# A change to a kernel

A Trainium2 kernel in raw Bass for eight cores. Each change is traced through the code before it is run; then its result is given, and at the end why.

## The inputs

From the reference program:

~~~python
D_MODEL = 1024
BATCH = 2
SEQ = 8192
DEPTH = 2
N_MIXERS = 2
CONV_WIDTH = 31
POOL_WINDOWS = (2, 4, 8, 16)
N_POOL_GROUPS = len(POOL_WINDOWS)
POOL_GROUP_DIM = D_MODEL // N_POOL_GROUPS
D_FF = ((8 * D_MODEL // 3 + 255) // 256) * 256
N_ADA = 6
EPS = 1e-6
N_CONV_LAYERS = (DEPTH + 1) // 2
N_POOL_LAYERS = DEPTH // 2
def setup_inputs(seed: int = 0) -> dict:
    key = jax.random.key(seed)
    ks = iter(jax.random.split(key, 32))
    D, F = D_MODEL, D_FF
    nrm = lambda shape, s: jax.random.normal(next(ks), shape, jnp.float32) * s
    return {
        "x": nrm((BATCH, SEQ, D), 1.0),
        "c": nrm((BATCH, D), 1.0),
        "ada_w": nrm((DEPTH, D, N_ADA * D), 0.5 * D ** -0.5),
        "ada_b": nrm((DEPTH, N_ADA * D), 0.01),
        "norm_mix_g": 1.0 + nrm((DEPTH, D), 0.02),
        "norm_ffn_g": 1.0 + nrm((DEPTH, D), 0.02),
        "conv_w1": nrm((N_CONV_LAYERS, D, 2 * D), D ** -0.5),
        "conv_b1": nrm((N_CONV_LAYERS, 2 * D), 0.01),
        "conv_wdw": nrm((N_CONV_LAYERS, CONV_WIDTH, D), CONV_WIDTH ** -0.5),
        "conv_bdw": nrm((N_CONV_LAYERS, D), 0.01),
        "conv_ln_g": 1.0 + nrm((N_CONV_LAYERS, D), 0.02),
        "conv_ln_b": nrm((N_CONV_LAYERS, D), 0.01),
        "conv_w2": nrm((N_CONV_LAYERS, D, D), D ** -0.5),
        "conv_b2": nrm((N_CONV_LAYERS, D), 0.01),
        "pool_w": nrm((N_POOL_LAYERS, N_POOL_GROUPS, POOL_GROUP_DIM, POOL_GROUP_DIM), POOL_GROUP_DIM ** -0.5),
        "pool_ls": 1.0 + nrm((N_POOL_LAYERS, D), 0.02),
        "ffn_w_gate": nrm((DEPTH, D, F), D ** -0.5),
        "ffn_w_up": nrm((DEPTH, D, F), D ** -0.5),
        "ffn_w_down": nrm((DEPTH, F, D), F ** -0.5),
        "final_g": 1.0 + nrm((D,), 0.02),
    }
~~~

## The kernel

This version passes the check below. Parts that the changes do not touch are left out, as marked.

~~~python
import numpy as np
import contextlib
import concourse.bass as bass
import concourse.mybir as mybir
from concourse.bass_utils import run_bass_kernel_spmd
F32 = mybir.dt.float32
BF16 = mybir.dt.bfloat16
U8 = mybir.dt.uint8
AF = mybir.ActivationFunctionType
ALU = mybir.AluOpType
DSIZE = {F32: 4, BF16: 2, U8: 1}
D = 1024
NCH = 8
FF = 2816
NFC = 22
KW = 31
TOK = 2048
PH = 8
HB = 6
NB = HB + TOK // PH
NT = NB * PH
TB0 = [0, 54, 106, 158, 210]
TNB = [54, 52, 52, 52, 52]
NTL = len(TB0)
TILES = list(range(NTL))
SKIP = {"a1": 0, "a3": 4, "f0": 4, "pm": 4, "f1": 6, "fin": 6}
NG = 8
NM = 5
TAP = NG * NM
SPLIT = TB0[3]
HALO = NM - 1
PIECES = [(0, 4), (4, 4), (8, 4), (12, 4), (16, 3), (19, 3)]
NP = len(PIECES)
NF = 4
NMAX = PH * max(TNB)
EPS = 1e-6
ADA_BLK = 512
N_ADA_BLK = 6 * D // ADA_BLK
POOL_W = (2, 4, 8, 16)
QB = [12, 13, 13, 13, 13]
BANDC = PH * (13 + 3 * 12 + 3 * 2)
PV = {}
# ... lines 43 to 47 left out
NPV = _o
class Ev:
    def __init__(self, sem, keys, step=1):
        self.sem = sem
        self.at = {k: step * (i + 1) for i, k in enumerate(keys)}
def blocks(k, j):
    lo = SKIP[k] if j == 0 else 0
    return TB0[j] + lo, TNB[j] - lo
def ncols(k, j):
    return PH * blocks(k, j)[1]
def spread(groups, steps):
    out, s = [], 0
    for g in range(groups):
        k = -(-(steps - s) // (groups - g))
        out.append(list(range(s, s + k)))
        s += k
    return out
PE_LEN = {"mods": 5, "bw": 5, "st": 8, "pw1": 16, "conv": 3, "pw2": 8, "g": 8, "u": 8, "dn": 4, "q": 3, "mix": 5}
CHAIN_LEN = {"st": 0, "rt": 32, "rc": 8, "sc": 5, "ln": 7, "q": 9, "mix": 8, "sq": 3, "xb": 3, "y": 4, "mods": 6}
def weave(base, *tracks):
    out = []
    for n, (t, lo, hi) in enumerate([(base, 0, 1)] + list(tracks)):
        w = [(PE_LEN if n == 0 else CHAIN_LEN).get(s[0], 0) for s in t]
        total, at = max(1, sum(w)), 0
        for s, v in zip(t, w):
            out.append((lo + (hi - lo) * (at + (v / 2 if n == 0 else 0)) / total, n, s))
            at += v
    return [s for _, _, s in sorted(out, key=lambda v: v[:2])]
def sq(k, j):
    return [("sq", k, j, c) for c in range(NCH)]
def norm(k, j):
    return [("st", k, j), ("rt", k, j), ("rc", k, j)] + [("sc", k, j, c) for c in range(NCH)]
def lnorm(j):
    return [("st", "a3", j), ("rt", "a3", j), ("rc", "a3", j)] + [("ln", j, c) for c in range(NCH)]
def with_squares(steps, k, j):
    out = []
    for c, s in enumerate(steps):
        out += [s] + ([("sq", k, j, c - 1)] if c else [])
    return out + [("sq", k, j, NCH - 1)]
def ffn_unit(unit, before, k=None):
    dn = [("dn",) + before + (do,) for do in range(NCH)] if before else []
    dn = with_squares(dn, k, before[2]) if k else dn
    if not unit:
        return dn
    out = []
    for fi, share in enumerate(spread(PIECES[unit[1]][1], len(dn))):
        out += [("g",) + unit + (fi,), ("u",) + unit + (fi,)] + [dn[i] for i in share]
    return out
AFTER = 0.25
EARLY = [("pw1", 0, 0), ("pw1", 1, 0)]
def first_order():
# ... lines 99 to 102 left out
    nxt = norm("a1", 1)
    out += sq("a1", 1) + nxt[:3] + [("bw", 1), ("pw1", 2, 0), ("mask", 2)] + nxt[3:7] + [("pw1", 3, 0), ("mask", 3)] + nxt[7:]
    for j in TILES[1:]:
        steps = [("pw1", oc, j) for oc in range(4)]
        if j + 1 < NTL:
            nxt = sq("a1", j + 1) + norm("a1", j + 1)
            out += nxt[:8] + steps[:1] + nxt[8:11] + steps[1:2] + nxt[11:14] + steps[2:3] + nxt[14:17] + steps[3:] + nxt[17:]
        else:
            for oc in range(4):
                out += steps[oc:oc + 1] + [("cm", oc // 2, 2 * (oc % 2) + q) for q in range(2)]
    base = [(oc, j) for oc in (4, 5) for j in TILES]
    base += [(oc, j) for js in (TILES[:3], TILES[3:]) for oc in (6, 7) for j in js]
    after = {i: [] for i in range(len(base))}
    for c, at in enumerate(((1, 2), (3, 4), (5, 6), (8, 9), (10, 11), (13, 14), (16, 16), (18, 18))):
        if c in (6, 7):
            after[at[0] - 1].append(("halo", c))
        for g in range(NG):
            after[at[g // 4]].append(("conv", c, g, 0))
    for c, at in ((2, 3), (3, 5), (4, 7), (5, 10), (6, 12), (7, 15)):
        for q in range(4):
            after[at + q // 2].append(("cm", c, q))
    for i in range(4, 9):
        after[1 + 4 * (i - 4)] += [("mods", i), ("ada", i + 1)]
    after[5].append(("der", 0, "gm"))
    for i, t in enumerate([("xb", j, c) for j in TILES for c in range(NCH)]):
        after[8 + i // 4].append(t)
    for i, (oc, j) in enumerate(base):
        out += [("bw", oc // 2)] if j == 0 and oc % 2 == 0 else []
        out += [("pw1", oc, j)] + ([("mask", oc)] if j == 0 else []) + after[i]
        if i >= 17:
            out += sq("a3", 0)[2 * (i - 17):2 * (i - 16)]
    out += [("conv", 6, g, 1) for g in range(NG)] + sq("a3", 0)[6:] + lnorm(0)[:2]
    return out + [("conv", 7, g, 1) for g in range(NG)]
def order():
    out = first_order()
    out += [("mods", 9), ("der", 0, "ffn"), ("ada", 10), ("w2", 1), ("wt", 0, 0), ("wt", 0, 1)]
    before = None
    for k in range(NTL + 3):
        tracks = []
        if 2 <= k < NTL + 2:
            tracks += [(norm("f0", k - 2)[:2], AFTER, AFTER), (norm("f0", k - 2)[2:], AFTER + 0.1, AFTER + 0.5)]
        if k < NTL:
            tracks.append((lnorm(k) if k else lnorm(0)[2:], 0.3 if k > 1 else 0, 0.95))
        if k + 1 < NTL:
            tracks.append((sq("a3", k + 1), 0.6, 1))
        if k in (1, 3):
            n = 10 + k // 2
            out += [("mods", n), ("ada", n + 1)] + ([("der", 0, "gf")] if k == 3 else [])
        if k == NTL + 1:
            tracks.append(([("wt", 0, 2)], 0, 1))
        pw2 = with_squares([("pw2", k - 1, do) for do in range(NCH)], "f0", k - 1) if 1 <= k <= NTL else []
        u = []
        for p in range(2 if k >= 3 else 0):
# ... lines 156 to 163 left out
        _, p, j = unit
# ... lines 165 to 177 left out
        before = unit
    units = [(0, NP - 1, 0), (0, NP - 2, 3), (0, NP - 1, 1), (0, NP - 2, 4)] + [(0, NP - 1, j) for j in (2, 3, 4)]
    units += [(1, 0, j) for j in TILES]
    at = {u[2]: i for i, u in enumerate(units) if u[:2] == (0, NP - 1)}
# ... lines 182 to 201 left out
        before = unit
# ... lines 203 to 218 left out
def build_nc():
    nc = bass.Bass("TRN2", target_bir_lowering=False)
    x_d = nc.dram_tensor("x", [128, NCH, NT], F32, kind="ExternalInput").ap()
    pv_d = nc.dram_tensor("pv", [128, NPV], F32, kind="ExternalInput").ap()
    adaw_d = nc.dram_tensor("adaw", [2, N_ADA_BLK, 128, NCH * ADA_BLK], F32, kind="ExternalInput").ap()
    w1_d = nc.dram_tensor("w1", [4, 128, NCH * 512], F32, kind="ExternalInput").ap()
    wv_d = nc.dram_tensor("wv", [128, NCH * TAP * PH], F32, kind="ExternalInput").ap()
    w2_d = nc.dram_tensor("w2", [128, NCH * D], F32, kind="ExternalInput").ap()
    wg_d = nc.dram_tensor("wg", [2, 128, NCH * FF], F32, kind="ExternalInput").ap()
    wu_d = nc.dram_tensor("wu", [2, 128, NCH * FF], F32, kind="ExternalInput").ap()
    wd_d = nc.dram_tensor("wd", [2, 128, NFC * D], F32, kind="ExternalInput").ap()
    pw_d = nc.dram_tensor("pw", [128, 4 * 2 * 256], F32, kind="ExternalInput").ap()
    band_d = nc.dram_tensor("band", [128, 4 * BANDC], F32, kind="ExternalInput").ap()
    y_d = nc.dram_tensor("y", [128, NCH, TOK], F32, kind="ExternalOutput").ap()
    with contextlib.ExitStack() as st:
        SB_BYTES = 212480
        sb = st.enter_context(nc.sbuf_tensor("sb", [128, SB_BYTES], U8))
        ps = st.enter_context(nc.psum_tensor("ps", [128, 4096], F32))
        cur = [0]
        def carve(nbytes):
            a = cur[0]
            cur[0] = a + (nbytes + 63) // 64 * 64
            assert cur[0] <= SB_BYTES, ("SBUF overflow", cur[0])
            return a
        def view(off, shape, dt):
            n = int(np.prod(shape)) * DSIZE[dt]
            a = sb[:, off:off + n].bitcast(dt)
            if len(shape) == 2:
                a = a.rearrange("p (a b) -> p a b", a=shape[0])
            elif len(shape) == 3:
                a = a.rearrange("p (a b c) -> p a b c", a=shape[0], b=shape[1])
            return a
        def cols(buf, n):
            return buf[:, :n].rearrange("p (s b) -> p s b", s=PH)
        X = view(carve(NCH * NT * 4), [NCH, NT], F32)
        UV_off = carve(NCH * NT * 2)
        UV = view(UV_off, [NCH, PH, NB], BF16)
        PVS = view(carve(NPV * 4), [NPV], F32)
        MOD = view(carve(2 * 48 * 4), [2, 48], F32)
        DER = view(carve(2 * 6 * 8 * 4), [2, 6, 8], F32)
        CACT = view(carve(8 * 2), [8], BF16)
        CSIL = view(carve(8 * 4), [8], F32)
        SHB = view(carve(8 * 2), [8], BF16)
        B1E = view(carve(16 * 4), [16], F32)
        EQ = view(carve(16 * 2), [16], BF16)
        ONESD = view(carve(128 * 2), [128], BF16)
        EPSB = view(carve(4), [1], F32)
        RS = [view(carve(NMAX * 4), [NMAX], F32) for _ in range(2)]
        TB = [view(carve(NMAX * 4), [NMAX], F32) for _ in range(2)]
        SG = [view(carve(NMAX * 4), [NMAX], F32) for _ in range(2)]
        SLOT = 3 * NCH * NF * 128 * 2
        SQ_BYTES = NCH * 416 * 2
        HA_off = carve(NCH * NT * 2)
        HA = view(HA_off, [NCH, NT], BF16)
        SQF = view(HA_off + SLOT, [NCH, 416], BF16)
        MEAN = view(HA_off + SLOT + SQ_BYTES, [416], F32)
# ... lines 275 to 278 left out
        SQA = view(R_off + NCH * D * 2, [NCH, 416], BF16)
        CM_off = R_off + NCH * D * 2
        CM = [view(CM_off + i * TAP * 256, [TAP, 16, PH], BF16) for i in range(2)]
        UP_off = CM_off + 2 * TAP * 256
        UP = [view(UP_off + i * NG * NB * 2, [NG, NB], BF16) for i in range(3)]
        UPB = [view(UP_off + 2 * NG * NB * 2 + i * NG * (HALO + NB - SPLIT) * 2, [NG, HALO + NB - SPLIT], BF16) for i in range(2)]
# ... lines 285 to 293 left out
        PW = view(P_off, [4, 2, 256], BF16)
        BAND = view(P_off + 4096, [4, BANDC], BF16)
        Q = [view(P_off + 4096 + 3520 + i * D * 2, [D], BF16) for i in range(5)]
        SQP = view(P_off + 4096 + 3520 + 5 * D * 2, [NCH, 416], BF16)
        assert 4 * BANDC * 2 <= 3520 and 4096 + 3520 + 5 * D * 2 + SQ_BYTES <= SLOT
        ADA_off = carve(NCH * ADA_BLK * 2)
        ADA = view(ADA_off, [NCH, ADA_BLK], BF16)
        ADA4 = [view(o, [NCH, ADA_BLK], BF16) for o in (UV_off + 4 * NT * 2, ADA_off, HA_off, HA_off + NCH * ADA_BLK * 2)]
        HM = view(ADA_off, [NCH, 416], BF16)
        Z_off = carve(2 * NF * 416 * 2)
        Z = [view(Z_off + i * NF * 416 * 2, [NF, 416], BF16) for i in range(2)]
        WV = view(Z_off, [NCH * TAP, PH], BF16)
        SQZ = view(Z_off, [NCH, 416], BF16)
        PSB = [ps[:, b * 512:(b + 1) * 512] for b in range(8)]
        def pv(name, i=0, n=1):
            return PVS[:, PV[name] + i: PV[name] + i + n]
        def mod_vec(L, v):
            return MOD[:, L, v * 8:(v + 1) * 8]
        def xv(k, j, c):
            t = X[:, c, PH * TB0[j]:PH * (TB0[j] + TNB[j])].rearrange("p (s b) -> p s b", s=PH)
            return t[:, :, TNB[j] - blocks(k, j)[1]:]
        def uv(k, j, c):
            b0, nb = blocks(k, j)
            return UV[:, c, :, b0:b0 + nb]
        ALL = order()
        def of(*kinds):
            return [s for s in ALL if s[0] in kinds]
        PAIR = of("pw1", "g")
        PAIR_I = {s: i for i, s in enumerate(PAIR)}
        OUT = of("conv", "pw2", "dn", "mix")
        BANKED = [t for s in ALL if s[0] in ("mods", "bw", "st", "q", "conv", "pw2", "dn", "mix")
                  for t in ([s, ("var",) + s[1:]] if s[:2] == ("st", "a3") else [s])]
        BANKED_I = {s: i for i, s in enumerate(BANKED)}
        TBS = [s for s in of("sc", "ln") if s[1] != "a1"]
        TBS_I = {s: i for i, s in enumerate(TBS)}
        STS = of("st")
        UNITS = []
        for s in of("g"):
            if s[1:4] not in UNITS:
                UNITS.append(s[1:4])
        UNIT_I = {u: i for i, u in enumerate(UNITS)}
        RING = [(L, p) for L in (0, 1) for p in range(NP)]
        RING_SLOT = [0, 1, 2, 0, 1, 2, 1, 2, 0, 1, 2, 0]
        def sem(name):
            return st.enter_context(nc.semaphore(name))
# ... lines 339 to 341 left out
        d_ada = sem("d_ada")
        d_wv = sem("d_wv")
        d_w1 = [sem("d_w1_%d" % i) for i in range(4)]
        d_w2 = [sem("d_w2_%d" % i) for i in range(2)]
        d_pw = sem("d_pw")
        d_up = [sem("d_up%d" % i) for i in range(3)]
        d_v = [sem("d_v%d" % i) for i in range(3)]
        d_rg = [[sem("d_r%s%d" % (k, i)) for i in range(3)] for k in "gud"]
        d_y = sem("d_y")
        pe_mod = Ev(sem("pe_mod"), of("mods"))
        pe_bw = Ev(sem("pe_bw"), of("bw"))
        pe_stat = Ev(sem("pe_stat"), STS)
        pe_pw1 = Ev(sem("pe_pw1"), of("pw1"))
        pe_g = Ev(sem("pe_g"), of("g"))
        pe_u = Ev(sem("pe_u"), of("u"))
# ... lines 357 to 375 left out
        dve_tb = Ev(sem("dve_tb"), TBS)
        dve_u = Ev(sem("dve_u"), of("pw1"))
        dve_mask = Ev(sem("dve_mask"), of("mask"))
        dve_halo = Ev(sem("dve_halo"), of("halo"))
# ... lines 380 to 383 left out
        def slot_of(L, p):
            return RING_SLOT[RING.index((L, p))]
        def ring_need(L, p):
            return 16 * RING_SLOT[:RING.index((L, p)) + 1].count(slot_of(L, p))
        def sq_buf(k, j):
            if (k, j) == ("a3", 0):
                return SQZ
            return {"a1": SQ1, "a3": SQA, "pm": SQP}.get(k, SQF)
        def up_need(c, h):
            return 16 * NG * (c // 3 + 1 + h)
        def conv_part(c, h):
            if c < 6:
                return UP[c % 3], 0, HALO, NB
            return (UPB[c - 6], SPLIT - HALO, SPLIT, NB) if h else (UP[c % 3], 0, HALO, SPLIT)
        def rs_buf(k):
            return RS[1] if k in ("a3", "pm") else RS[0]
        def last_use(k, j):
            return {"a3": ("ln", j, NCH - 1), "fin": ("y", j, NCH - 1)}.get(k, ("sc", k, j, NCH - 1))
        def b1_col(oc, gate):
            return B1E[:, 4 * (oc // 2) + 2 * gate + oc % 2:][:, :1]
        def pair_banks(s):
            i = PAIR_I[("g",) + s[1:] if s[0] == "u" else s] % 2
            return PSB[2 + 2 * i], PSB[3 + 2 * i]
        def bank_of(s):
            return PSB[(0, 1, 6, 7)[BANKED_I[s] % 4]]
        def part(j, i):
            if i < 0:
                return 0, PH * 2, Q[0]
            return (PH * 2 if j == 0 else 0) + i * PH * QB[j], PH * QB[j], Q[(1 + 4 * j + i) % 5]
        def band_own(j, i, g, lo=0):
            rows = PH * QB[j]
            o = 0 if j else PH * 13 + PH * 12 * (0 if i else 1 + lo)
            return BAND[:rows, g, o:o + rows]
        def band_past(j, i, g):
            o = PH * (13 + 3 * 12) + 16 * (2 if (j, i) == (0, 0) else 1 if j == 0 or (j, i) == (1, 0) else 0)
            return BAND[:part(*past(j, i))[1], g, o:o + 16]
        def past(j, i):
            return (j, i - 1) if i or j == 0 else (j - 1, 3)
        with nc.Block() as block:
            @block.sync
            def _(e):
                def up_load(c, h=0):
                    part = c >= 6
                    e.wait_ge(dve_u.sem, dve_u.at["pw1", c, 2 if part and h == 0 else NTL - 1])
                    e.wait_ge(dve_mask.sem, dve_mask.at["mask", c])
                    if c == 0:
                        e.wait_ge(pe_stat.sem, pe_stat.at["st", "a1", NTL - 1])
                    if c >= 3 and h == 0:
                        e.wait_ge(d_v[c % 3], 16 * NG * (c // 3))
                    if h:
                        e.wait_ge(d_v[5 % 3], up_need(5, 0))
                    lo, hi = (SPLIT, NB) if h else (0, SPLIT if part else NB)
                    buf, b0, _, _ = conv_part(c, h)
                    for g in range(NG):
                        e.dma_start(out=buf[:, g, lo - b0:hi - b0],
                                    in_=UV[16 * g:16 * (g + 1), c, :, lo:hi]).then_inc(d_up[c % 3], 16)
                def v_store(c, h=0):
                    buf, b0, lo, hi = conv_part(c, h)
                    for g in range(NG):
                        e.wait_ge(act_v.sem, act_v.at["conv", c, g, h])
                        if g == 0:
                            e.wait_ge(d_up[c % 3], up_need(c, h))
                        e.dma_start(out=UV[16 * g:16 * (g + 1), c, :, lo:hi], in_=buf[:, g, lo - b0:hi - b0]).then_inc(d_v[c % 3], 16)
                e.dma_start(out=PVS, in_=pv_d).then_inc(d_pv, 16)
                for j in TILES:
                    if j == 1:
                        e.wait_ge(d_ada4[0], 16)
                    if j == 2:
                        e.wait_ge(d_x[1], 16)
                    a, b = PH * TB0[j], PH * (TB0[j] + TNB[j])
                    e.dma_start(out=X[:, :, a:b], in_=x_d[:, :, a:b]).then_inc(d_x[j], 16)
                up_load(0)
                for c in range(1, NCH):
                    up_load(c)
                    v_store(c - 1)
                up_load(6, 1)
                v_store(7)
                up_load(7, 1)
                v_store(6, 1)
                v_store(7, 1)
                for j in TILES:
                    b0, nb = blocks("fin", j)
                    a = PH * (b0 - HB)
                    if j in (0, NTL - 1):
                        for c in range(NCH):
                            e.wait_ge(dve_y.sem, dve_y.at["y", j, c])
                            e.dma_start(out=y_d[:, c, a:a + PH * nb].rearrange("p (s b) -> p s b", s=PH),
                                        in_=xv("fin", j, c)).then_inc(d_y, 16)
                    else:
                        e.wait_ge(dve_y.sem, dve_y.at["y", j, NCH - 1])
                        e.dma_start(out=y_d[:, :, a:a + PH * nb], in_=X[:, :, PH * b0:PH * (b0 + nb)]).then_inc(d_y, 16)
                e.wait_ge(d_y, 16 * (NTL - 2 + 2 * NCH))
            @block.gpsimd
            def _(e):
                def ada(i):
                    L, b = divmod(i, N_ADA_BLK)
                    src = adaw_d[L, b].rearrange("p (k c) -> p k c", k=NCH)
                    if i < 4:
                        e.dma_start(out=ADA4[i], in_=src).then_inc(d_ada4[i], 16)
                        return
                    if i == 4:
                        e.wait_ge(pe_mod.sem, pe_mod.at["mods", 1])
                    else:
                        e.wait_ge(pe_mod.sem, pe_mod.at["mods", i - 1])
                    e.dma_start(out=ADA, in_=src).then_inc(d_ada, 16)
                def w1(b):
                    if b == 3:
                        e.wait_ge(pe_pw1.sem, pe_pw1.at["pw1", 3, NTL - 1])
                    e.dma_start(out=W1[b], in_=w1_d[b].rearrange("p (k c) -> p k c", k=NCH)).then_inc(d_w1[b], 16)
                def w2(h):
                    e.wait_ge(pe_pw1.sem, pe_pw1.at["pw1", 7 if h else 1, NTL - 1])
                    if h == 1:
                        e.wait_ge(d_v[(NCH - 1) % 3], up_need(NCH - 1, 0))
                    a = NCH // 2
                    e.dma_start(out=W2[:, a * h:a * (h + 1), :],
                                in_=w2_d[:, a * h * D:a * (h + 1) * D].rearrange("p (k c) -> p k c", k=a)).then_inc(d_w2[h], 16)
                def weights(L, p):
                    f0, nf = PIECES[p]
                    r = RING.index((L, p))
                    s = RING_SLOT[r]
                    g, u, d = ring[s]
                    if r == 0:
                        e.wait_ge(pe_pw1.sem, pe_pw1.at["pw1", NCH - 1, NTL - 1])
                    elif r == 1:
                        for c in range(NCH - 3, NCH):
                            e.wait_ge(d_v[c % 3], up_need(c, 1 if c >= 6 else 0))
                        e.wait_ge(pe_out.sem, pe_out.at["conv", NCH - 1, NG - 1, 1])
                    elif r == 2:
                        e.wait_ge(pe_out.sem, pe_out.at["pw2", NTL - 1, NCH - 1])
                        e.wait_ge(pe_stat.sem, pe_stat.at["st", "a3", NTL - 1])
                    elif r == 8:
                        e.wait_ge(pe_out.sem, pe_out.at["mix", NTL - 1, NCH - 1])
                        e.wait_ge(pe_stat.sem, pe_stat.at["st", "pm", NTL - 1])
                    else:
                        prev = max(i for i in range(r) if RING_SLOT[i] == s)
                        e.wait_ge(pe_out.sem, pe_out.at[("dn",) + RING[prev] + (NTL - 1, NCH - 1)])
                    off = NCH * 128 * f0
                    e.dma_start(out=g[:, :, :nf * 128],
# ... lines 522 to 532 left out
                w1(1)
                e.wait_ge(d_x[NTL - 1], 16)
                e.dma_start(out=WV, in_=wv_d.rearrange("p (a r) -> p a r", r=PH)).then_inc(d_wv, 16)
                w1(2)
                ada(4)
                w1(3)
                w2(0)
                for s in ALL:
                    if s[0] == "ada":
                        ada(s[1])
                    elif s[0] == "w2":
                        w2(s[1])
                    elif s[0] == "wt":
                        weights(s[1], s[2])
                    elif s[0] == "pool":
                        e.wait_ge(pe_out.sem, pe_out.at["dn", 0, NP - 3, NTL - 1, NCH - 1])
                        e.dma_start(out=PW, in_=pw_d.rearrange("p (g k c) -> p g k c", g=4, k=2)).then_inc(d_pw, 16)
                        e.dma_start(out=BAND, in_=band_d.rearrange("p (g c) -> p g c", g=4)).then_inc(d_pw, 16)
            @block.tensor
            def _(e):
# ... lines 553 to 572 left out
                def pair_free(s):
                    i = PAIR_I[s]
                    if i >= 2:
                        t = PAIR[i - 2]
                        if t[0] == "pw1":
                            e.wait_ge(dve_u.sem, dve_u.at[t])
                        else:
                            e.wait_ge(dve_z.sem, dve_z.at[("u",) + t[1:]])
# ... lines 581 to 596 left out
                def shift_bias(s):
                    b = s[1]
                    e.wait_ge(d_w1[b], 16)
                    e.wait_ge(dve_der.sem, dve_der.at[0, "sh"])
                    bank_free(s)
                    for jj in range(4):
                        for kc in range(NCH):
                            m = e.matmul(bank_of(s)[:, jj:jj + 1], W1[b][:, kc, jj * 128:(jj + 1) * 128], SHB[:, kc:kc + 1],
                                         start=kc == 0, stop=kc == NCH - 1)
                    m.then_inc(pe_bw.sem, 1)
                def stat(s):
# ... lines 608 to 619 left out
                    m.then_inc(pe_stat.sem, 1)
                def pw1(s):
                    _, oc, j = s
                    n = ncols("a1", j)
                    a = PH * TB0[j]
                    w = W1[oc // 2]
                    jj = oc % 2
                    if j == 0:
                        e.wait_ge(d_w1[oc // 2], 16)
                    pair_free(s)
                    pa, pg = pair_banks(s)
                    for kc in range(NCH):
                        if oc == 0:
                            e.wait_ge(dve_h.sem, dve_h.at["sc", "a1", j, kc])
                        e.matmul(pa[:, :n], w[:, kc, jj * 128:(jj + 1) * 128], HA[:, kc, a:a + n],
                                 start=kc == 0, stop=kc == NCH - 1)
                    for kc in range(NCH):
                        m = e.matmul(pg[:, :n], w[:, kc, 256 + jj * 128:256 + (jj + 1) * 128], HA[:, kc, a:a + n],
                                     start=kc == 0, stop=kc == NCH - 1)
                    m.then_inc(pe_pw1.sem, 1)
                def conv(s):
                    _, c, g, h = s
                    if g == 0:
                        e.wait_ge(d_up[c % 3], up_need(c, h))
                        e.wait_ge(dve_cm.sem, dve_cm.at["cm", c, 3])
                        if h:
                            e.wait_ge(dve_halo.sem, dve_halo.at["halo", c])
                    bank_free(s)
                    buf, b0, lo, hi = conv_part(c, h)
                    for m_ in range(NM):
                        m = e.matmul(bank_of(s)[:, :hi - lo], CM[c % 2][:, g * NM + m_].rearrange("p a r -> p (a r)"),
                                     buf[:, g, lo - b0 - m_:hi - b0 - m_], start=m_ == 0, stop=m_ == NM - 1)
                    m.then_inc(pe_out.sem, 1)
                def pw2(s):
                    _, j, do = s
                    n = ncols("f0", j)
                    if j == 0 and do == 0:
                        e.wait_ge(d_w2[0], 16)
                        e.wait_ge(d_w2[1], 16)
# ... lines 659 to 665 left out
                def gate(s):
# ... lines 667 to 669 left out
                    pair_free(s)
                    if j == 0 and fi == 0:
                        e.wait_ge(d_rg[0][slot_of(L, p)], ring_need(L, p))
                    for kc in range(NCH):
# ... lines 674 to 677 left out
                    m.then_inc(pe_g.sem, 1)
                def up(s):
                    _, L, p, j, fi = s
                    k = "f%d" % L
                    n = ncols(k, j)
                    if j == 0 and fi == 0:
                        e.wait_ge(d_rg[1][slot_of(L, p)], ring_need(L, p))
                    for kc in range(NCH):
                        m = e.matmul(cols(pair_banks(s)[1], n), ring[slot_of(L, p)][1][:, kc, fi * 128:(fi + 1) * 128],
                                     uv(k, j, kc), start=kc == 0, stop=kc == NCH - 1)
                    m.then_inc(pe_u.sem, 1)
# ... lines 689 to 758 left out
            def _(e):
                def square(s):
                    _, k, j, c = s
                    n = ncols(k, j)
                    if c == 0:
# ... lines 764 to 767 left out
                        if k == "a1":
                            e.wait_ge(d_x[j], 16)
                        if k == "a3" and j == 0:
                            e.wait_ge(dve_cm.sem, dve_cm.at["cm", NCH - 1, 3])
                        if k == "a3" and j == 1:
                            e.wait_ge(pe_out.sem, pe_out.at["conv", NCH - 1, NG - 1, 1])
                        if k == "f0" and j == 0:
                            e.wait_ge(pe_pw1.sem, pe_pw1.at["pw1", NCH - 1, NTL - 1])
                        if k == "pm" and j == 0:
                            e.wait_ge(pe_out.sem, pe_out.at["dn", 0, NP - 3, NTL - 1, NCH - 1])
                    if k == "a3":
                        e.wait_ge(d_v[c % 3], up_need(c, 1 if c >= 6 and j >= 3 else 0))
                    if k == "f0":
                        e.wait_ge(dve_x.sem, dve_x.at["pw2", j, c])
                    if k == "pm":
                        e.wait_ge(dve_x.sem, dve_x.at["dn", 0, NP - 1, j, c])
                    if k == "f1":
                        e.wait_ge(dve_x.sem, dve_x.at["mix", j, c])
# ... lines 786 to 810 left out
                def normed(s):
                    _, k, j, c = s
                    n = ncols(k, j)
                    L = 1 if k in ("pm", "f1") else 0
# ... lines 815 to 832 left out
                def ln(s):
                    _, j, c = s
                    n = ncols("a3", j)
                    e.wait_ge(dve_tb.sem, dve_tb.at[s])
                    e.activation(uv("a3", j, c), cols(TB[TBS_I[s] % 2], n), AF.Silu, bias=pv("lnb", c),
                                 scale=pv("lng", c)).then_inc(act_tb.sem, 1)
                def sg_free(s):
                    i = PAIR_I[s]
                    if i >= 2:
                        t = PAIR[i - 2]
                        if t[0] == "pw1":
                            e.wait_ge(dve_u.sem, dve_u.at[t])
                        else:
                            e.wait_ge(dve_z.sem, dve_z.at[("u",) + t[1:]])
                    return SG[i % 2]
                def sigmoid(s):
                    _, oc, j = s
                    n = ncols("a1", j)
                    sg = sg_free(s)
                    e.wait_ge(pe_pw1.sem, pe_pw1.at[s])
                    if j == 0 and oc % 2 == 0:
                        e.wait_ge(dve_b1.sem, dve_b1.at["bw", oc // 2])
                    e.activation(sg[:, :n], pair_banks(s)[1][:, :n], AF.Sigmoid, bias=b1_col(oc, 1)).then_inc(act_sg.sem, 1)
                def gate(s):
                    n = ncols("f%d" % s[1], s[3])
                    sg = sg_free(s)
                    e.wait_ge(pe_g.sem, pe_g.at[s])
                    e.activation(sg[:, :n], pair_banks(s)[0][:, :n], AF.Silu).then_inc(act_sg.sem, 1)
                def conv(s):
                    _, c, g, h = s
                    buf, b0, lo, hi = conv_part(c, h)
                    e.wait_ge(pe_out.sem, pe_out.at[s])
                    if c >= 6 and (g, h) == (0, 0):
                        e.wait_ge(dve_halo.sem, dve_halo.at["halo", c])
                    e.activation(buf[:, g, lo - b0:hi - b0], bank_of(s)[:, :hi - lo], AF.Identity,
                                 bias=pv("bdw", c * NG + g)).then_inc(act_v.sem, 1)
                def x_bias(s):
                    _, j, c = s
                    if (j, c) == (0, 0):
                        e.wait_ge(dve_der.sem, dve_der.at[0, "gm2"])
                    e.wait_ge(dve_h.sem, dve_h.at["sc", "a1", j, c])
                    e.activation(xv("f0", j, c), xv("f0", j, c), AF.Identity, bias=DER[:, 0, 2, c:c + 1]).then_inc(act_xb.sem, 1)
                def q(s):
                    _, j, i, h = s
                    _, rows, buf = part(j, i)
                    e.wait_ge(pe_q.sem, pe_q.at[s])
                    if j:
                        e.wait_ge(pe_out.sem, pe_out.at["mix", j - 1, NCH - 1])
                    e.copy(buf[:rows, h * 512:(h + 1) * 512], bank_of(s)[:rows, :]).then_inc(act_q.sem, 1)
                e.wait_ge(d_pv, 16)
                e.activation(CSIL, pv("c", 0, 8), AF.Silu).then_inc(act_csil.sem, 1)
# ... lines 884 to 910 left out
            def _(e):
                def mod(s):
                    L, b = divmod(s[1], N_ADA_BLK)
                    e.wait_ge(pe_mod.sem, pe_mod.at[s])
                    e.tensor_tensor(MOD[:, L, 4 * b:4 * b + 4], bank_of(s)[:, 0:4], pv("adab", L * 48 + 4 * b, 4),
                                    ALU.add).then_inc(dve_mod.sem, 1)
# ... lines 917 to 935 left out
                def bias(s):
                    b = s[1]
                    e.wait_ge(pe_bw.sem, pe_bw.at[s])
                    e.tensor_tensor(B1E[:, 4 * b:4 * b + 4], bank_of(s)[:, 0:4], pv("b1", 4 * b, 4), ALU.add).then_inc(dve_b1.sem, 1)
                def recip(s):
                    _, k, j = s
                    n = ncols(k, j)
                    rs = rs_buf(k)
                    if k == "a3":
                        e.wait_ge(act_mean.sem, act_mean.at[j])
                        e.tensor_tensor(rs[:, :n], MEAN[:, :n], MEAN[:, :n], ALU.mult).then_inc(dve_var.sem, 1)
                        e.wait_ge(dve_var.sem, dve_var.at[j, 0])
                        e.tensor_tensor(rs[:, :n], bank_of(("var", k, j))[:, :n], rs[:, :n], ALU.subtract).then_inc(dve_var.sem, 1)
                    e.wait_ge(act_rt.sem, act_rt.at[s])
                    e.reciprocal(rs[:, :n // 2], rs[:, :n // 2])
                def recip_rest(s):
                    _, k, j = s
                    n = ncols(k, j)
                    rs = rs_buf(k)
                    e.reciprocal(rs[:, n // 2:n], rs[:, n // 2:n]).then_inc(dve_rs.sem, 1)
                def tb_free(s):
                    i = TBS_I[s]
                    if i >= 2:
                        e.wait_ge(act_tb.sem, act_tb.at[TBS[i - 2]])
                    return TB[i % 2]
                def scaled(s):
                    _, k, j, c = s
                    n = ncols(k, j)
                    if c == 0:
                        e.wait_ge(dve_rs.sem, dve_rs.at["rc", k, j])
                    tb = tb_free(s)
                    e.tensor_tensor(cols(tb, n), xv(k, j, c), cols(rs_buf(k), n), ALU.mult).then_inc(dve_tb.sem, 1)
                def modulated(s):
                    _, k, j, c = s
                    n = ncols(k, j)
                    a = PH * TB0[j]
                    if c == 0:
                        e.wait_ge(dve_rs.sem, dve_rs.at["rc", k, j])
                        if j == 0:
                            e.wait_ge(dve_der.sem, dve_der.at[0, "mix"])
                    e.scalar_tensor_tensor(cols(HA[:, c, a:a + n], n), xv(k, j, c), DER[:, 0, 0, c:c + 1], cols(rs_buf(k), n),
                                           ALU.mult, ALU.mult).then_inc(dve_h.sem, 1)
                def ln(s):
                    _, j, c = s
                    n = ncols("a3", j)
                    if c == 0:
                        e.wait_ge(dve_rs.sem, dve_rs.at["rc", "a3", j])
                    tb = tb_free(s)
                    e.tensor_tensor(cols(tb, n), uv("a3", j, c), cols(MEAN, n), ALU.subtract).then_inc(dve_cen.sem, 1)
                    e.wait_ge(dve_cen.sem, dve_cen.at[s])
                    e.tensor_tensor(tb[:, :n], tb[:, :n], rs_buf("a3")[:, :n], ALU.mult).then_inc(dve_tb.sem, 1)
                def glu(s):
                    _, oc, j = s
                    n = ncols("a1", j)
                    e.wait_ge(act_sg.sem, act_sg.at[s])
                    e.scalar_tensor_tensor(uv("a1", j, oc), cols(pair_banks(s)[0], n), b1_col(oc, 0),
                                           cols(SG[PAIR_I[s] % 2], n), ALU.add, ALU.mult).then_inc(dve_u.sem, 1)
                def mask(s):
                    c = s[1]
                    e.wait_ge(dve_u.sem, dve_u.at["pw1", c, 0])
                    e.tensor_scalar(UV[:, c, :, 0:HB], UV[:, c, :, 0:HB], pv("mask"), None, ALU.mult).then_inc(dve_mask.sem, 1)
                def conv_matrices(s):
                    _, c, q = s
                    n = TAP // 4
                    if c == 0 and q == 0:
                        e.wait_ge(d_wv, 16)
                    if c >= 2:
                        e.wait_ge(pe_out.sem, pe_out.at["conv", c - 2, NG - 1, 0])
                    w = WV[:, c * TAP + q * n:c * TAP + (q + 1) * n, :]
                    e.tensor_tensor(CM[c % 2][:, q * n:(q + 1) * n],
                                    w.rearrange("p a (o r) -> p a o r", o=1).to_broadcast([128, n, 16, PH]),
                                    EQ.rearrange("p (o c r) -> p o c r", o=1, r=1).to_broadcast([128, n, 16, PH]),
                                    ALU.mult).then_inc(dve_cm.sem, 1)
                def halo(s):
                    c = s[1]
                    e.wait_ge(d_up[c % 3], up_need(c, 0))
                    if c == 6:
                        e.wait_ge(d_v[5 % 3], up_need(5, 0))
                    e.tensor_copy(UPB[c - 6][:, :, 0:HALO], UP[c % 3][:, :, SPLIT - HALO:SPLIT]).then_inc(dve_halo.sem, 1)
                def product(s):
                    _, L, p, j, fi = s
                    n = ncols("f%d" % L, j)
                    z = Z[UNIT_I[L, p, j] % 2]
                    if s == ("u", 0, 0, 0, 0):
                        e.wait_ge(dve_cm.sem, dve_cm.at["cm", NCH - 1, 3])
                    e.wait_ge(pe_u.sem, pe_u.at[s])
                    g = ("g",) + s[1:]
                    e.wait_ge(act_sg.sem, act_sg.at[g])
                    e.tensor_tensor(z[:, fi, :n], pair_banks(s)[1][:, :n], SG[PAIR_I[g] % 2][:, :n],
                                    ALU.mult).then_inc(dve_z.sem, 1)
                def update(s, k, j, c, gate):
                    n = ncols(k, j)
                    e.wait_ge(pe_out.sem, pe_out.at[s])
                    e.scalar_tensor_tensor(xv(k, j, c), cols(bank_of(s), n), gate, xv(k, j, c), ALU.mult,
                                           ALU.add).then_inc(dve_x.sem, 1)
                def final(s):
                    _, j, c = s
                    n = ncols("fin", j)
                    if c == 0:
                        e.wait_ge(dve_rs.sem, dve_rs.at["rc", "fin", j])
                    e.wait_ge(act_sq.sem, act_sq.at["sq", "fin", j, c])
                    e.scalar_tensor_tensor(xv("fin", j, c), xv("fin", j, c), pv("fing", c), cols(RS[0], n), ALU.mult,
                                           ALU.mult).then_inc(dve_y.sem, 1)
# ... lines 1039 to 1088 left out
def _chunked(v):
    v = np.asarray(v, np.float32)
    lead = v.shape[:-1]
    n = v.shape[-1] // 128
    return np.moveaxis(v.reshape(lead + (n, 128)), -1, 0)
def _kmajor(w):
    K, N = w.shape
    return np.ascontiguousarray(w.reshape(K // 128, 128, N).transpose(1, 0, 2))
def _pool_band(w, nb0, nb, seq_start):
    t0, t1 = (np.arange(n)[None, :] * PH + np.arange(PH)[:, None] for n in (nb0, nb))
    t0, t1 = t0.reshape(-1) - PH * nb0, t1.reshape(-1)
    out = (np.arange(2)[None, :] * PH + np.arange(PH)[:, None]).reshape(-1)
    past = ((out[None, :] - t0[:, None]) < w).astype(np.float32) / w
    gap = t1[None, :] - t1[:, None]
    own = ((gap >= 0) & (gap < w)) / np.where(seq_start, np.minimum(w, t1 + 1), w)[None, :]
    own = own.astype(np.float32) - (gap == 0)
    return past * (0.0 if seq_start else 1.0), own.astype(np.float32)
def _bf16(a):
    u = np.ascontiguousarray(a, np.float32).view(np.uint32).astype(np.uint64)
    u = (u + 0x7FFF + ((u >> 16) & 1)) >> 16 << 16
    return u.astype(np.uint32).view(np.float32)
def prepare_inputs(x, c, ada_w, ada_b, norm_mix_g, norm_ffn_g, conv_w1, conv_b1, conv_wdw, conv_bdw,
# ... lines 1111 to 1114 left out
    B, S, _ = x.shape
# ... lines 1116 to 1138 left out
    def piece_major(w):
        parts = []
        for (f0, nf) in PIECES:
            parts.append(_kmajor(w[:, f0 * 128:(f0 + nf) * 128]).reshape(128, -1))
        return np.concatenate(parts, axis=1)
# ... lines 1144 to 1174 left out
        def put(name, arr):
            arr = np.asarray(arr, f).reshape(128, -1)
            pvv[:, PV[name]:PV[name] + arr.shape[1]] = arr
# ... lines 1178 to 1194 left out
def untile(y):
    out = np.empty((TOK // PH, PH, D), np.float32)
    for j in TILES:
        b0, nb = blocks("fin", j)
        a = b0 - HB
        out[a:a + nb] = y[:, :, PH * a:PH * (a + nb)].reshape(128, NCH, PH, nb).transpose(3, 2, 1, 0).reshape(nb, PH, D)
    return out.reshape(TOK, D)
def assemble(results, B, S):
    per_seq = S // TOK
    out = np.empty((B, S, D), np.float32)
    for core, r in enumerate(results):
        b = core // per_seq
        k = core % per_seq
        out[b, k * TOK:(k + 1) * TOK] = untile(r["y"])
    return out
_NC_CACHE = {}
def kernel(**inputs):
    x = inputs["x"]
    B, S, _ = x.shape
    in_maps = prepare_inputs(**inputs)
    if 0 not in _NC_CACHE:
        _NC_CACHE[0] = build_nc()
    res = run_bass_kernel_spmd(_NC_CACHE[0], in_maps, core_ids=list(range(8)))
    return assemble(res.results, B, S)
~~~

## The check

Each version is built for the chip and then run in the instruction-level simulator with its race detector on. The run must end, and the outputs must be finite and agree with the reference within bounds. A version can fail by a data race, a semaphore race, a deadlock, NaN or inf, wrong values, a read of memory that it has not written, or a refusal by the build. The simulator fills memory that was never written with NaN and refuses most reads of bytes that still belong to an earlier tile. The race detector takes semaphore waits and drains, with what follows from them, as order. Queue order serves between TensorE's matmuls and transposes, except in the row-tile case below; on another engine it does not order a compute instruction's write after an earlier compute instruction's read, whatever the distance. It also counts as data races, when nothing orders them, two engines on one PSUM bank and 32-partition quadrant, reads included; two matmuls from different row tiles of one tiling mode into one bank and quadrant; and two Pool instructions in which different Q7 cores both read or both write the same 16 partitions, the cores being counted from each operand's start partition. A wait on an engine's compute instruction covers its earlier compute instructions. Most reads of SBUF or PSUM bytes last written under another tensor's name are refused, padding included.

## Change 1, to the kernel above

~~~diff
--- before.py
+++ after.py
@@ -129,6 +129,8 @@
     for i, (oc, j) in enumerate(base):
         out += [("bw", oc // 2)] if j == 0 and oc % 2 == 0 else []
         out += [("pw1", oc, j)] + ([("mask", oc)] if j == 0 else []) + after[i]
+        if (oc, j) in ((6, NTL - 1), (7, NTL - 1)):
+            out.append(("up", oc))
         if i >= 17:
             out += sq("a3", 0)[2 * (i - 17):2 * (i - 16)]
     out += [("conv", 6, g, 1) for g in range(NG)] + sq("a3", 0)[6:] + lnorm(0)[:2]
@@ -345,6 +347,7 @@
         d_w2 = [sem("d_w2_%d" % i) for i in range(2)]
         d_pw = sem("d_pw")
         d_up = [sem("d_up%d" % i) for i in range(3)]
+        d_upb = [sem("d_upb%d" % i) for i in range(2)]
         d_v = [sem("d_v%d" % i) for i in range(3)]
         d_rg = [[sem("d_r%s%d" % (k, i)) for i in range(3)] for k in "gud"]
         d_y = sem("d_y")
@@ -422,27 +425,24 @@
         with nc.Block() as block:
             @block.sync
             def _(e):
-                def up_load(c, h=0):
-                    part = c >= 6
-                    e.wait_ge(dve_u.sem, dve_u.at["pw1", c, 2 if part and h == 0 else NTL - 1])
+                def up_load(c):
+                    e.wait_ge(dve_u.sem, dve_u.at["pw1", c, 2 if c >= 6 else NTL - 1])
                     e.wait_ge(dve_mask.sem, dve_mask.at["mask", c])
                     if c == 0:
                         e.wait_ge(pe_stat.sem, pe_stat.at["st", "a1", NTL - 1])
-                    if c >= 3 and h == 0:
+                    if c >= 3:
                         e.wait_ge(d_v[c % 3], 16 * NG * (c // 3))
-                    if h:
-                        e.wait_ge(d_v[5 % 3], up_need(5, 0))
-                    lo, hi = (SPLIT, NB) if h else (0, SPLIT if part else NB)
-                    buf, b0, _, _ = conv_part(c, h)
+                    hi = SPLIT if c >= 6 else NB
                     for g in range(NG):
-                        e.dma_start(out=buf[:, g, lo - b0:hi - b0],
-                                    in_=UV[16 * g:16 * (g + 1), c, :, lo:hi]).then_inc(d_up[c % 3], 16)
+                        e.dma_start(out=UP[c % 3][:, g, :hi], in_=UV[16 * g:16 * (g + 1), c, :, :hi]).then_inc(d_up[c % 3], 16)
                 def v_store(c, h=0):
                     buf, b0, lo, hi = conv_part(c, h)
                     for g in range(NG):
                         e.wait_ge(act_v.sem, act_v.at["conv", c, g, h])
-                        if g == 0:
-                            e.wait_ge(d_up[c % 3], up_need(c, h))
+                        if g == 0 and h:
+                            e.wait_ge(d_upb[c - 6], 16 * NG)
+                        elif g == 0:
+                            e.wait_ge(d_up[c % 3], up_need(c, 0))
                         e.dma_start(out=UV[16 * g:16 * (g + 1), c, :, lo:hi], in_=buf[:, g, lo - b0:hi - b0]).then_inc(d_v[c % 3], 16)
                 e.dma_start(out=PVS, in_=pv_d).then_inc(d_pv, 16)
                 for j in TILES:
@@ -456,9 +456,7 @@
                 for c in range(1, NCH):
                     up_load(c)
                     v_store(c - 1)
-                up_load(6, 1)
                 v_store(7)
-                up_load(7, 1)
                 v_store(6, 1)
                 v_store(7, 1)
                 for j in TILES:
@@ -490,6 +488,11 @@
                     if b == 3:
                         e.wait_ge(pe_pw1.sem, pe_pw1.at["pw1", 3, NTL - 1])
                     e.dma_start(out=W1[b], in_=w1_d[b].rearrange("p (k c) -> p k c", k=NCH)).then_inc(d_w1[b], 16)
+                def up_rest(c):
+                    e.wait_ge(dve_u.sem, dve_u.at["pw1", c, NTL - 1])
+                    e.wait_ge(d_v[5 % 3], up_need(5, 0))
+                    for g in range(NG):
+                        e.dma_start(out=UPB[c - 6][:, g, HALO:], in_=UV[16 * g:16 * (g + 1), c, :, SPLIT:]).then_inc(d_upb[c - 6], 16)
                 def w2(h):
                     e.wait_ge(pe_pw1.sem, pe_pw1.at["pw1", 7 if h else 1, NTL - 1])
                     if h == 1:
@@ -540,6 +543,8 @@
                 for s in ALL:
                     if s[0] == "ada":
                         ada(s[1])
+                    elif s[0] == "up":
+                        up_rest(s[1])
                     elif s[0] == "w2":
                         w2(s[1])
                     elif s[0] == "wt":
@@ -640,7 +645,10 @@
                 def conv(s):
                     _, c, g, h = s
                     if g == 0:
-                        e.wait_ge(d_up[c % 3], up_need(c, h))
+                        if h:
+                            e.wait_ge(d_upb[c - 6], 16 * NG)
+                        else:
+                            e.wait_ge(d_up[c % 3], up_need(c, 0))
                         e.wait_ge(dve_cm.sem, dve_cm.at["cm", c, 3])
                         if h:
                             e.wait_ge(dve_halo.sem, dve_halo.at["halo", c])
~~~

### Trace

1. Hunks in order.
- `first_order`: appends `("up", 6)` and `("up", 7)` after base entries (6,4) and (7,4).
- Semaphores: two new ones, `d_upb[0..1]`.
- Sync `up_load`: loses its `h` argument and now loads only `UP[c % 3]`, columns 0 to `hi`.
- `v_store`: with h=1 it waits on `d_upb[c - 6]` at 16*8 = 128; with h=0 it still waits on `d_up`.
- Sync order: the calls `up_load(6, 1)` and `up_load(7, 1)` go.
- Pool queue: the new `up_rest(c)` fills `UPB[c-6][:, g, HALO:]` from `UV[..., SPLIT:]`, and the dispatcher gains an `"up"` case.
- TensorE `conv`: the h=1 wait moves to `d_upb`.

2. Positions. `base` has 20 entries: 0–4 are oc 4, 5–9 oc 5, 10–12 (6,0..2), 13–15 (7,0..2), 16–17 (6,3),(6,4), 18–19 (7,3),(7,4). So `("up", 6)` follows `after[17]`, which ends with `("mods", 8), ("ada", 9)`, and `("up", 7)` follows index 19. The second half of conv 6 is emitted after the loop, so both steps come before it. The new kind is "up"; the FFN kind is "u", so `of("conv", ...)`, `PAIR` and `BANKED` do not change. The dispatchers of TensorE, ScalarE and VectorE are left out. They already receive the kinds "ada", "w2" and "wt", which belong to no compute engine.

3. Shapes and bytes. NB = 262, SPLIT = 158, HALO = 4. `UPB` is [8, 108]: 1728 bytes each, 3456 for two, inside `UP[2]` (8*262*2 = 4192). The destination slice is [128, 104]; the source is [16, 8, 104]; 13312 elements each. The old h=1 form gave lo-b0 = 158-154 = 4 and hi-b0 = 108, so the slices are identical. Both sides are bf16 in SBUF, so there is no cast. The Trainium skill allows plain copies from the Pool queue, and the source steps partitions only in dim 0. Nothing new is carved.

4. Can `up_rest` overwrite `UP[2]` while it is in use? Users of `UP[2]` are c = 2 and c = 5. `up_rest` waits `d_v[2] >= up_need(5, 0)` = 16*8*(1+1) = 256. `d_v[2]` receives 128 from `v_store(2)` and 128 from `v_store(5)`, nothing more, so 256 means both stores have finished reading. Each store of c=5 waited `act_v` for its group, which followed `pe_out` for the matmuls reading that group. Loads, matmul reads, ScalarE writes and store reads of c=5 are therefore all behind the wait. `e.wait_ge(d_v[5 % 3], up_need(5, 0))` holds for UPB[0] and UPB[1] alike.

5. Does `halo` collide with the DMA? It writes columns 0:4 of `UPB[c - 6]`; the DMA writes 4:108. The bytes are disjoint. Halo 6 itself waits `d_v[2]` at 256, and halo 7 follows it on VectorE, so both are also clear of conv 5.

6. Is the source complete? Columns 158:262 of channel c come from `glu` at j = 3 and j = 4 (TB0 158 and 210). `e.wait_ge(dve_u.sem, dve_u.at["pw1", c, NTL - 1])` covers j=4 and, being on the same engine, j=3. The removed wait on `dve_mask` guarded columns 0:6, which this load does not touch; the h=0 load keeps that wait.

7. Reads of `UPB`. `conv(6,0,1)` waits `d_upb[0]` at 128, all eight group loads, plus `dve_halo`. Its reads start at column 4-m for m = 0..4, so columns 0 to 107, all written. Groups 1 to 7 follow on the TensorE queue. `conv(7,0,1)` does the same with `d_upb[1]`. ScalarE then overwrites columns 4:108 of one group after `pe_out.at[s]`, whose matmuls were the readers of that group, and TensorE had already waited for the DMA write. No unwritten byte is read.

8. Write-back over the source: `v_store(6,1)` writes `UV[..., 6, :, 158:262]`, which `up_rest(6)` reads on another queue. Issue order gives nothing across queues, but `e.wait_ge(d_upb[c - 6], 16 * NG)` at g=0 proves every read complete before the first write. `v_store(6,0)` touches 4:158 only, which makes it disjoint from a concurrent `up_rest(6)`.

9. Counts. `d_up[0]` now gets loads 0, 3, 6: 384. `up_need(6,0)` = 16*8*3 = 384. `d_up[1]` with 1, 4, 7 likewise totals 384. The printed waits at `up_need(c, 1)` that remain (`square`, `weights`) are on `d_v`, where stores still bring 384 + 128 = 512. No printed wait expects 512 of `d_up` any longer.

10. Could different increments meet a wait? Each `d_upb` has one batch of 128 and is only awaited at 128. A harder case is `d_v[0] >= 384` in `square("a3", 0, 6)`, while `v_store(6,1)` also increments `d_v[0]`. Nothing printed makes Sync await completion of `v_store(6,0)` first. Before the change, the Sync calls between them waited on `dve_u`, `d_v[2]`, and on `d_up[0]` at 512, which counts loads, not stores. So the removed waits never named the completion of `v_store(6,0)`. The one thing altered is that the loads awaited formerly sat behind those stores on the Sync queue. The Trainium skill says DMA completion is not FIFO per issuing engine, so that order carried no guarantee; if the detector does grant order within a queue, the two store batches still share Sync's. The change leaves this pair as it stood, a residual uncertainty.

11. Deadlock. Pool reaches `up_rest(6)` after `ada(9)`, which waits mods 8. `up_rest(6)` needs pw1 (6,4) and `v_store(5)`. Sync issues `v_store(5)` after `up_load(6)`, which needs pw1 (6,2), mask 6 and `d_v[0]` 256 from `v_store(3)`. None of that needs a later Pool item: mods 9 uses `ada(9)`, already issued. `up_rest(7)` needs pw1 (7,4), which does not depend on conv 6 second half. Then `w2(1)` needs `d_v[1]` 384, from `v_store(7)`, fed by the first half of conv 7. Sync's `v_store(6,1)` waits for Pool's load, while on Sync that load waits for the earlier `v_store(5)`. The graph has no cycle.

12. Later overwriting of the region: `weights` r==1 waits `d_v` for c = 5, 6, 7 in full and the last conv of channel 7. Each h=1 store follows its `d_upb` wait, so the Pool loads are finished too. The exact aliases of the ring slots are left out; other waits there are unchanged.

13. Weighing: no fault follows from the printed lines. The riskiest new access is the Pool queue's write into `UPB`, which aliases `UP[2]`, and the wait on `d_v[2]` at 256 closes it. The write-back is closed by the `d_upb` wait. The `d_v[0]` pair in step 10 is the main doubt. The forecast is a pass.

Verdict before the run: it passes the check (chance of passing: 87 in 100).

### Result

The version failed with a semaphore race.

~~~text
SemaphoreRace: Activation (I-11077) waits for semaphore $124 d_v0 >= 384, which can be met by SP (I-244) (incremented it to 272), SP (I-246) (incremented it to 288), SP (I-248) (incremented it to 304), SP (I-250) (incremented it to 320), SP (I-252) (incremented it to 336), SP (I-254) (incremented it to 352), SP (I-256) (incremented it to 368), SP (I-258) (incremented it to 384) and also by SP (I-250) (incremented it to 320), SP (I-252) (incremented it to 336), SP (I-254) (incremented it to 352), SP (I-256) (incremented it to 368), SP (I-258) (incremented it to 384), SP (I-278) (incremented it to 400), SP (I-280) (incremented it to 416), SP (I-282) (incremented it to 432): on hardware the wait may pass after either.
~~~

## Trying a fix

Activation's wait is `square("a3", j, 6)` with j below 3: `up_need(6, 0)` = 384. `v_store(6)` raises `d_v0` from 256 to 384 (I-244 to I-258). `v_store(6, 1)` supplies I-278, I-280 and I-282, which can stand in for missing first-half stores. Formerly `v_store(6, 1)` awaited `d_up[0]` at 512, counting loads issued on Sync behind `v_store(6)`. On each DMA engine their strongly ordered increments followed those stores' increments. Moving the loads to Pool with `d_upb` removed that order; step 10 names the pair but misses this. Each second-half store batch must follow its first half's full count. `v_store` is the one place covering all waiters. Channel 7 has the same slip on `d_v[1]`, in `square` and `w2(1)`.

~~~diff
--- before.py
+++ after.py
@@ -441,4 +441,5 @@
                         e.wait_ge(act_v.sem, act_v.at["conv", c, g, h])
                         if g == 0 and h:
+                            e.wait_ge(d_v[c % 3], up_need(c, 0))
                             e.wait_ge(d_upb[c - 6], 16 * NG)
                         elif g == 0:
~~~

Before its second half, each of channels 6 and 7 now waits for 384, so every later increment follows the eight counted ones. Both first halves are already issued on Sync and need nothing from the second halves, so no cycle arises. Totals stay 512, and the waits at 512 are unchanged. The Pool loads remain and `d_upb` still guards the write-back. The remaining risk is another order that the moved loads supplied to left-out lines. Chance of passing: 91 in 100.

The patched version passed the check.

The run confirms that the fault is gone; the patched version was not run on a chip. The wait cures channel 6 and keeps the loads on Pool. "Channel 7 has the same slip" is false: `sq("a3", 0)[6:]` waits for `d_v[1]` at 384 before conv 7's second half, if Activation's left-out dispatch follows `ALL`. "The one place" and "must" are too strong: separate semaphores would also do.

## Why change 1 failed

The deciding rule is in the Trainium skill's DMA page: two DMAs in flight that share a semaphore can fill the count early, observed stale on trn2. Increments beyond a count are safe when ordered after the wait or after the counted increments. Before the change, the full count of `up_load(6, 1)` gave the second order; `d_upb` says nothing about `v_store(6)`. A chip could square stale `UV` (not run).

The trace in hindsight. Step 10 found the right pair and dismissed it. It said the loads "formerly sat behind those stores on the Sync queue" but "that order carried no guarantee", and concluded "The change leaves this pair as it stood".

The DMA page's warning about completion order concerns a later k = 1 DMA after a k = 16 one. Here `[128, ...]` against `[16, 8, ...]` gives k = 16 for stores and loads alike, so the full load counts did cover the earlier stores on every engine.

Its premise also clashed with the record: the version before the change had the same wait at 384 and the same two batches and passed, so something there must have ordered them. Sharing Sync does not order two store batches' completions across 16 engines.

Step 9 checked the total of 512 but not the intermediate 384. Step 11's `d_v[1]` at 384 "from `v_store(7)`" is sound, although `v_store(7, 1)` adds to the same semaphore. In the printed order `sq("a3", 0)[6:]`, which waits for that 384, comes before the second half of conv 7, whose `act_v` events `v_store(7, 1)` awaits; Activation's dispatch lines are left out and likely follow that order. The second half of conv 6 comes before those squares, so `d_v[0]` has no such protection, and the wait in the patched version is needed for channel 6 alone. Step 13's pass rests on step 10's dismissal. Step 2 errs in a detail that does not matter here: `after[17]` does not end with `("mods", 8), ("ada", 9)`, since the later loop appends four `xb` steps to it.

To carry over. When a DMA moves to another issuing queue, list every wait on its completion that also ordered earlier DMAs of the old queue. For each intermediate count on a shared DMA semaphore, check that later increments are ordered after the wait or after the increments that it counts.
